# A change to a kernel

A Trainium2 kernel in raw Bass. Each change is traced through the code before it is run; then its result is given, and at the end why.

## The inputs

From the reference program:

~~~python
D_MODEL = 1024
BATCH = 1
SEQ = 256
DEPTH = 1
N_HEADS = 8
N_KV = 2
HEAD_DIM = 64
HPG = N_HEADS // N_KV
NSA_WIDTH = N_HEADS * HEAD_DIM
KV_WIDTH = N_KV * HEAD_DIM
ROPE_DIM = HEAD_DIM // 4
ROPE_THETA = 500000.0
CMP_BLOCK = 32
CMP_STRIDE = 16
SLC_BLOCK = 64
N_SLC = 16
WINDOW = 512
Q_BLOCK = 128
PHI_HIDDEN = 256
N_BRANCH = 3
LRU_WIDTH = D_MODEL
LRU_BLOCKS = 8
LRU_BD = LRU_WIDTH // LRU_BLOCKS
LRU_C = 8.0
CONV_W = 4
D_FF = 4 * D_MODEL
EPS = 1e-6
NEG = -1e30
FORCE_SCORE = 1e4
COL_WIDTHS = (NSA_WIDTH,) + (KV_WIDTH,) * 6 + (N_BRANCH * N_HEADS, LRU_WIDTH, LRU_WIDTH, 2 * D_MODEL)
IN_COLS = sum(COL_WIDTHS)
DEPTH_2 = 2
D_FF_2 = 2816
D_MIX = D_MODEL
N_KV_HEADS = 2
GROUP = N_HEADS // N_KV_HEADS
ATTN_W = N_HEADS * HEAD_DIM
KV_W = N_KV_HEADS * HEAD_DIM
CONV_CH = D_MIX - ATTN_W
CONV_WIDTH = 31
WINDOW_2 = 128
BLOCK = 128
ROT_DIM = HEAD_DIM // 4
PLE_DIM = 256
IN_W = ATTN_W + 2 * KV_W + 2 * CONV_CH
_drawn_inputs = setup_inputs
def setup_inputs(seed=0):
    out = dict(first_inputs(seed))
    for name, value in second_inputs(seed + 1).items():
        if name != "x":
            out[name + "_2"] = value
    return out
def setup_inputs(seed=0):
    import zlib
    import numpy as np
    out = dict(_drawn_inputs(seed))
    spreads = {}
    factors = {'norm1_w': 6.987,
     'q_norm_w': 8.0,
     'k_norm_w': 8.0,
     'phi_k_pos': 8.0,
     'phi_v_pos': 64.0,
     'conv_b': 3.979,
     'lru_ba': 22.187,
     'lru_bx': 8.0,
     'norm2_w': 3.159,
     'ffn1_norm_2': 8.0,
     'mix_norm_2': 3.561,
     'sinks_2': 44.008,
     'conv_ln_g_2': 37.936,
     'conv_ln_b_2': 43.544,
     'attn_out_norm_2': 46.048,
     'conv_out_norm_2': 48.432,
     'ffn2_norm_2': 8.0,
     'ple_norm_2': 59.728,
     'final_norm_2': 8.677,
     'conv_b_2': 8.0}
    for name, (base, spread) in spreads.items():
        noise = np.random.default_rng([zlib.crc32(name.encode()), seed]).standard_normal(out[name].shape)
        drawn = base * np.exp(spread * noise) if base else spread * noise
        out[name] = __import__('jax').numpy.asarray(drawn.astype(out[name].dtype))
    for name, factor in factors.items():
        out[name] = (out[name] * factor).astype(out[name].dtype)
    return out
~~~

## The kernel

This version passes the check below. Parts that the changes do not touch are left out, as marked.

~~~python
from contextlib import ExitStack
import numpy as np
import concourse.bass as bass
from concourse import mybir
F32 = mybir.dt.float32
F32R = mybir.dt.float32r
I32 = mybir.dt.int32
ALU = mybir.AluOpType
ACT = mybir.ActivationFunctionType
AX_X = mybir.AxisListType.X
P = 128
S = 256
TT = S // P
D = 1024
KD = D // P
COLS = 512
UNIT_K = 2
EPS = 1e-6
NEG = -1e30
HEADS, HD, KV = 8, 64, 2
PAIRS = HEADS // 2
ROT = HD // 4
# ... lines 23 to 25 left out
NCMP = (S - CMP_BLOCK) // CMP_STRIDE + 1
ROWS_C = KV * NCMP
KPHI = CMP_BLOCK * HD // P
PHI = 256
TAPS1 = 4
# ... lines 31 to 34 left out
LAYERS = 2
# ... lines 36 to 38 left out
CONV = 512
KC = CONV // P
QUAD = P // KC
TAP_PAIRS = (TAPS2 + 1) // 2
# ... lines 43 to 59 left out
class Count:
    def __init__(self, const, terms=()):
        self.const, self.terms = const, [t for t in terms if t[0] is not None and t[1]]
    def __add__(self, n):
        return Count(self.const + n, self.terms)
    def slot(self, n):
        assert all(c % n == 0 for _, c in self.terms)
        return self.const % n
    def lap(self, n):
        assert all(c % n == 0 for _, c in self.terms)
        return Count(self.const // n, [(r, c // n) for r, c in self.terms])
    def value(self, times=1):
        v = self.const * times
        for r, c in self.terms:
            v = r * (c * times) + v
        return v
def wait(eng, sem, count, times=1):
    v = count.value(times)
    if not isinstance(v, int) or v > 0:
        eng.wait_ge(sem, v)
# ... lines 80 to 95 left out
U = units_of(KD)
# ... lines 97 to 107 left out
N_UNITS = dict(_U1 + _U2)
# ... lines 109 to 118 left out
HI_TURNS = Plan([("norm1", 4), ("nsa", 2), ("merged", 4), ("norm2", 4), ("ff", 2 * NF), ("norm_in", 2)],
# ... lines 120 to 125 left out
RSTD = Plan([("norm1", 1), ("norm2", 1)], [("La_norm", 1), ("Lmix", 1), ("Lb_norm", 1)])
ROOTS = Plan([("norm1", 1), ("qk", 1), ("kc", 1), ("lru", 2), ("norm2", 1)],
# ... lines 128 to 130 left out
SCORES = Plan([("vec", 3), ("hid", 1), ("slc", 3), ("win", 3)],
              [("Latt", 3), ("Lsum", 3)])
OUTS = Plan([("vec", 2)], [])
# ... lines 134 to 136 left out
class Chain:
    def __init__(self, eng, sem):
        self.eng, self.sem, self.n = eng, sem, 0
    def note(self, ins):
        self.n += 1
        ins.then_inc(self.sem, 1)
        return Count(self.n)
    def after(self, count):
        wait(self.eng, self.sem, count)
    def link(self, ins):
        self.after(self.note(ins))
def joint_heads(m):
    return (HEADS, P) if m == 0 else (HEADS // KV, S)
def constants():
# ... lines 151 to 167 left out
    c[:ROWS_C, C_ROPEC:C_ROPEC + 2 * ROT] = np.tile(rope(ends), (KV, 1))
    c[:, C_INV:C_INV + HALF] = inv
    for head in range(HEADS):
        for n in range(NCMP):
            c[(head // (HEADS // KV)) * NCMP + n, C_SEL + head * NCMP + n] = 1.0
# ... lines 173 to 175 left out
def build(nc, a, consts, out, layers=LAYERS):
    ctx = ExitStack()
    with ctx:
        def sb(name, shape, dt=F32, stack=ctx):
            return stack.enter_context(nc.sbuf_tensor(name, shape, dt))
# ... lines 181 to 194 left out
        vec2 = sb("vec2", [P, LAYERS + 1, NV2])
        taps2 = sb("taps2", [P, LAYERS, 2 * KC * TAP_PAIRS])
        sinks = sb("sinks", [P, LAYERS, HEADS])
# ... lines 198 to 206 left out
        stage = sb("stage", [P, STAGE, UNIT_K, COLS])
        w_hi = sb("w_hi", [P, SPLIT, UNIT_K, COLS], F32R)
        w_lo = sb("w_lo", [P, SPLIT, UNIT_K, COLS], F32R)
        x_hi = sb("x_hi", [P, KD, S], F32R)
        x_lo = sb("x_lo", [P, KD, S], F32R)
# ... lines 212 to 214 left out
        x_rt, th, raw1, raw2, rawt, gate, x2_hi, x2_lo, diag = overlay(
            ctx, [("x_rt", [P, KD, TAPS1 - 1 + S]), ("th", [P, KD // 2, S])],
            [("raw1", [NV1, P]), ("raw2", [LAYERS * NV2, P]), ("rawt", [TAPS2 * KC, LAYERS, P])],
            [("gate", [P, 4, TT, COLS])], [("x2_hi", [P, KD, S], F32R), ("x2_lo", [P, KD, S], F32R)],
            [("diag", [P, 2 * KC, PAIRS_PE, QUAD])])
        attn, mixer, mix2, mlp, lay = ExitStack(), ExitStack(), ExitStack(), ExitStack(), ExitStack()
        qk, kd, sm, p_t = overlay(
            attn, [("qk", [P, TT, 12, HD]), ("kd", [P, TT, 4, 2, HD])],
# ... lines 223 to 228 left out
        mx, negm, den, coef = (sb(name, [P, 2, HEADS], stack=attn) for name in ("mx", "negm", "den", "coef"))
        mixo, z = overlay(attn, [("mixo", [P, TT, 512])], [("z", [P, 4, S])])
        gy = sb("gy", [P, TT, D], stack=mixer)
        lru_r, lru_i, lru_hi, lru_lo, zj_hi, zj_lo = overlay(
            mixer, [("lru_r", [P, KD, S]), ("lru_i", [P, KD, S])],
            [("lru_hi", [P, KD, S], F32R), ("lru_lo", [P, KD, S], F32R)],
            [("zj_hi", [P, 2, KPHI, ROWS_C], F32R), ("zj_lo", [P, 2, KPHI, ROWS_C], F32R)])
        w_gates, nsa_hi, nsa_lo = overlay(
            mixer, [("w_gates", [P, 2, KD, P])], [("nsa_hi", [P, 4, S], F32R), ("nsa_lo", [P, 4, S], F32R)])
        cd, xc = overlay(mixer, [("cd", [P, TT, 4, 2, HD])], [("xc", [P, KD, S])])
        zj, pc, pc_t = overlay(mixer, [("zj", [P, KPHI, KV, NCMP])],
                               [("pc", [P, TT, HEADS, NCMP]), ("pc_t", [HEADS * NCMP, S])])
        gsig = sb("gsig", [P, TT, 3, HEADS], stack=mixer)
        softp = sb("softp", [P, 9, KD], stack=mixer)
        qk_ss = sb("qk_ss", [P, TT * 12], stack=mixer)
        w_phi2 = sb("w_phi2", [P, 2, 2, HD], stack=mixer)
        ghid = sb("ghid", [ROWS_C, 2 * PHI], stack=mixer)
        ghid_t = sb("ghid_t", [P, 4, ROWS_C], stack=mixer)
        kvc = sb("kvc", [ROWS_C, 2, HD], stack=mixer)
# ... lines 248 to 255 stand in the diff
        mixer.close()
        attn.close()
        qk2 = sb("qk2", [P, TT, HEADS + KV, HD], stack=mix2)
        vv2 = sb("vv2", [P, TT, P], stack=mix2)
        kd2 = sb("kd2", [P, TT, KV, 2, HD], stack=mix2)
        qt2 = sb("qt2", [P, PAIRS, S], stack=mix2)
        kt2 = sb("kt2", [P, KV, S], stack=mix2)
# ... lines 263 to 265 left out
        y = sb("y", [P, KC, S], stack=mix2)
        ropet2 = sb("ropet2", [P, TT, HEADS + KV, ROT], stack=mix2)
        mx2, negm2, dsum2, esink2 = (sb(name, [P, 2, HEADS], stack=mix2) for name in ("mx2", "negm2", "dsum2", "esink2"))
        coef2 = sb("coef2", [P, 2, HEADS], stack=mix2)
        u = sm2[:, 1, :].rearrange("p (t n) -> p t n", t=TT)
        y_late = pt2[:, :, :].rearrange("p s (n x) -> p (s n) x", x=S)
        ysq = sm2[:, 0, :].rearrange("p (n s) -> p n s", n=KC)
# ... lines 273 to 288 left out
        u_t = sb("u_t", [P, 2 * KC, TAPS2 - 1 + S], stack=lay)
# ... lines 290 to 296 left out
        pair = ctx.enter_context(nc.psum_tensor("pair", [P, 2, 512], F32))
        score, outp = pair[:, 0, :], pair[:, 1, :]
        s_x = [sem(f"s_x{c}") for c in range(2)]
# ... lines 300 to 304 left out
        s_small = sem("s_small")
# ... lines 306 to 311 left out
        unit_used = sem("unit_used")
# ... lines 313 to 316 left out
        score_done, score_free = sem("score_done"), sem("score_free")
        out_done, out_free = sem("out_done"), sem("out_free")
# ... lines 319 to 377 left out
        FIRST_COL = {"xr0": OFF_XR, "xr1": OFF_XR + COLS, "q": 0, "ks": OFF_KV, "kw": OFF_KW, "yr0": OFF_YR,
# ... lines 379 to 388 left out
        L_COL = {"Lkv": HEADS * HD, "Lca": HEADS * HD + 2 * KV * HD,
                 "Lcg": HEADS * HD + 2 * KV * HD + CONV}
        def width(name):
            return W_KW if name == "kw" else 2 * KV * HD if name == "Lkv" else PHI if name in phi1 else COLS
        def tiles_of(name):
            return 1 if name.startswith("Lple") else UNIT_K
# ... lines 395 to 405 left out
        def shifted_pair(k, c, i):
            quad = 2 * k + i
            dst = u_t[quad * QUAD:(quad + 1) * QUAD, c::KC, TAPS2 - 1 - i:TAPS2 - 1 - i + S]
# ... lines 409 to 411 left out
        def _(sp):
            def load(name, source, layer=None, step=None, per_step=0, k=0, units=None):
                for i in units if units is not None else range(N_UNITS[name]):
# ... lines 415 to 423 left out
            def x_half(c):
                cols = slice(c * COLS, (c + 1) * COLS)
                sp.dma_start(h[:, :, cols], a["x"][0].rearrange("(t p) n -> p t n", p=P)[:, :, cols]).then_inc(s_x[c], 16)
# ... lines 427 to 436 left out
            from_in("ks", [0])
            x_half(1)
            from_in("ks", range(1, U))
            from_in("q")
            sp.dma_start(ct[:, C_EARLY:], consts[:, C_EARLY:]).then_inc(s_table, 16)
            for l in range(LAYERS):
# ... lines 443 to 447 left out
            sp.dma_start(sinks[:, :, :], a["sinks_2"].partition_broadcast(P)).then_inc(s_vecs2, 16)
            for t in range(TT):
                sp.dma_start(pos_i[:, t:t + 1], a["positions_2"][0, t * P:(t + 1) * P].unsqueeze(1)).then_inc(s_vecs2, 16)
            for name in ["kw", "xr0", "phi_k", "xr1", "phi_v", "yr0", "yr1", "gm0", "gm1", "gm2", "gm3"]:
# ... lines 452 to 481 left out
                    load(f"Lgate{c}", of_layer(wpleg, layer, c * COLS), layer)
            for t in range(TT):
                sp.wait_ge(s_result[t], 1)
                sp.dma_start(out[0, t * P:(t + 1) * P, :], xs[:, t, :]).then_inc(s_out, 16)
# ... lines 486 to 501 stand in the diff
            for layer in range(layers):
                if layer:
                    wait(pool, turn_hi, HI_TURNS.at("Lp", 1, layer - 1))
                pool.dma_start(pcur[:, :, :], p_rows[:, layer * TT:(layer + 1) * TT, :]).then_inc(s_pcur, 16)
# ... lines 506 to 510 left out
                pool.dma_start(gn[:, :], a["ple_norm_2"][layer].partition_broadcast(P)).then_inc(s_late, 16)
            pool.wait_ge(s_emb, layers)
            pool.dma_start(gn[:, :], a["final_norm_2"].partition_broadcast(P)).then_inc(s_late, 16)
# ... lines 514 to 516 left out
        def _(act):
            def split(name, layer=None, step=None, per_step=0, k=0, units=None):
                for i in units if units is not None else range(N_UNITS[name]):
                    n = UNITS.at(name, i + k, layer, step, per_step)
                    wait(act, landed[n.slot(STAGE)], n.lap(STAGE) + 1, 16)
                    if n.const >= SPLIT:
                        wait(act, unit_used, n + (1 - SPLIT))
                    t, w = tiles_of(name), width(name)
                    act.activation(w_hi[:, n.slot(SPLIT), 0:t, 0:w], stage[:, n.slot(STAGE), 0:t, 0:w],
                                   ACT.Copy).then_inc(hi_done, 1)
            def chunk_done(name, layer=None, step=None, k=0):
                wait(act, unit_used, UNITS.at(name, k * N_UNITS[name] + N_UNITS[name], layer, step, 2 * N_UNITS[name]))
# ... lines 529 to 547 left out
            def rms_boundary(last, norm, dst, gain, first, residual, layer=None):
                n_last, a = N_UNITS[last], min(3, N_UNITS[last] // 2)
# ... lines 550 to 564 left out
            def norm_first(layer):
                for k in (0, 1):
                    name, n, of = norm_turn(layer, k)
                    turned_hi(x2_hi, name, n, vec2[:, layer, V2["ffn1"]:V2["ffn1"] + KD], of, at=2 * k)
# ... lines 569 to 588 left out
            def joint_exps(name, m, s, exps, neg, sums, layer=None, sink=None):
# ... lines 590 to 597 left out
                ins.then_inc(score_free, 1)
# ... lines 599 to 606 left out
            vector_rows(raw1, V1["norm1"], a["norm1_w"][0], s_norm)
# ... lines 608 to 610 left out
            act.dma_start(raw1[V1["conv_w"]:V1["conv_w"] + TAPS1 * KD, :],
                          a["conv_w"][0].rearrange("j (r p) -> (j r) p", p=P)).then_inc(s_const, 16)
            act.dma_start(raw1[V1["ba"]:V1["ba"] + KD, :], a["lru_ba"][0]).then_inc(s_const, 16)
            act.dma_start(raw1[V1["bx"]:V1["bx"] + KD, :], a["lru_bx"][0]).then_inc(s_const, 16)
            for name in ["k", "v"]:
                act.dma_start(raw1[V1["pos_" + name]:V1["pos_" + name] + KPHI, :],
# ... lines 617 to 630 stand in the diff
            root(stat[:, 0:TT], "norm1", bias=eps)
            split("q")
            act.wait_ge(s_lam, 1)
            act.activation(softp[:, 3, :], softp[:, 2, :], ACT.Exp).then_inc(s_elam, 1)
# ... lines 635 to 640 left out
            b = chunk_done("ks")
# ... lines 642 to 644 left out
            rows_scaled(lambda t: qk[:, t, HEADS:HEADS + KV, :], heads(b, 2 * P, 3 * P), ACT.Copy)
            rows_scaled(lambda t: vv[:, t, 0, :], lambda t: acc[b][:, t, 3 * P:], ACT.Copy).then_inc(acc_free[b], 1)
            split("kw")
            b = chunk_done("q")
            rows_scaled(lambda t: qk[:, t, 0:HEADS, :], heads(b, 0, COLS), ACT.Copy).then_inc(acc_free[b], 1)
# ... lines 650 to 664 left out
            def xr_in(k):
                turned_copy(x_rt[:, 2 * k:2 * k + 2, TAPS1 - 1:], f"xr{k // 2}", k % 2)
# ... lines 667 to 696 left out
            def gate_rows(c):
# ... lines 698 to 700 left out
                elif c == 2:
# ... lines 702 to 709 left out
            split("xr0", units=[0])
            zj_round(0)
            split("xr0", units=[1])
            zj_round(1)
            split("xr0", units=[2])
            b = chunk_done("kw")
            rows_scaled(lambda t: qk[:, t, HEADS + KV:, :], heads(b, 0, P), ACT.Copy)
# ... lines 717 to 719 left out
            split("xr0", units=[3])
            split("phi_k", units=range(0, 2))
            root(qk_ss[:, :], "qk", bias=eps)
# ... lines 723 to 739 left out
            evacuated(act, "kw")
# ... lines 741 to 750 left out
            wait(act, unit_used, UNITS.at("phi_v", units_of(KPHI)))
            act.activation(ghid[:, :], score[0:ROWS_C, :], ACT.Gelu_apprx_tanh).then_inc(score_free, 1)
# ... lines 753 to 757 left out
            act.activation(ghid_t[:, :, :],
                           turn[n.slot(2)][:, 0:4 * ROWS_C].rearrange("p (k s) -> p k s", k=4),
# ... lines 760 to 762 left out
            root(kcr[:, ROT:ROT + 1], "kc", bias=eps[0:ROWS_C, :])
# ... lines 764 to 793 left out
            act.activation(pc_t[:, :], turn[n.slot(2)][0:HEADS * NCMP, 0:S], ACT.Copy).then_inc(turn_free[n.slot(2)], 1)
# ... lines 795 to 915 left out
            for layer in range(layers):
# ... lines 917 to 929 left out
                rows_scaled(lambda t: qk2[:, t, 0:HEADS, :], heads(bq, 0, COLS), ACT.Copy, "q").then_inc(acc_free[bq], 1)
# ... lines 931 to 933 left out
                rows_scaled(lambda t: qk2[:, t, HEADS:HEADS + KV, :], heads(bk, 0, P), ACT.Copy).then_inc(s_krows, 1)
# ... lines 935 to 974 left out
                wait(act, s_conv, Count(1, [(layer, 1)]))
# ... lines 976 to 979 left out
                wait(act, score_free, SCORES.at("Lsum", 1, layer))
                act.activation(ysq[:, :, :], y[:, :, :], ACT.Square).then_inc(s_ysq, 1)
                wait(act, score_done, SCORES.at("Lsum", 2, layer))
                act.activation(sig[:, 0, 0:S], score[:, 0:S], ACT.Sqrt, bias=eps).then_inc(score_free, 1)
# ... lines 984 to 987 left out
                wait(act, s_yn, Count(1, [(layer, 1)]))
                for n in range(KC + 1):
                    if n < KC:
                        act.activation(y[:, n, :], y[:, n, :], ACT.Silu, scale=vec2[:, layer, V2["ln_g"] + n:V2["ln_g"] + n + 1],
                                       bias=vec2[:, layer, V2["ln_b"] + n:V2["ln_b"] + n + 1]).then_inc(s_silu, 1)
                    if n > 0:
                        wait(act, s_silu, Count(n, [(layer, KC)]))
                        act.activation(x_hi[:, 4 + n - 1, :], y[:, n - 1, :], ACT.Copy,
                                       scale=vec2[:, layer, V2["conv"] + n - 1:V2["conv"] + n]).then_inc(s_convhi, 1)
                act.activation(ysq[:, :, :], y[:, :, :], ACT.Square).then_inc(s_ysq, 1)
                embedding_squares(1)
                wait(act, score_done, SCORES.at("Lsum", 3, layer))
                act.activation(stat[:, STATS["conv"]:STATS["conv"] + TT], score[:, 0:TT], ACT.Sqrt,
                               bias=eps).then_inc(score_free, 1)
# ... lines 1002 to 1034 left out
        def _(dve):
            chain = Chain(dve, dve_chain)
            link, note, after = chain.link, chain.note, chain.after
            def split(name, layer=None, step=None, per_step=0, k=0, units=None):
                for i in units if units is not None else range(N_UNITS[name]):
                    n = UNITS.at(name, i + k, layer, step, per_step)
                    wait(dve, hi_done, n + 1)
                    t, w = tiles_of(name), width(name)
                    dve.tensor_tensor(w_lo[:, n.slot(SPLIT), 0:t, 0:w], stage[:, n.slot(STAGE), 0:t, 0:w],
                                      w_hi[:, n.slot(SPLIT), 0:t, 0:w].bitcast(F32), ALU.subtract).then_inc(lo_done, 1)
            def chunk_done(name, layer=None):
                wait(dve, unit_used, UNITS.at(name, N_UNITS[name], layer))
# ... lines 1047 to 1057 left out
            def rms_boundary(parts, norm, hi, lo, gain, first, layer=None, at=None, before=lambda: None):
                n_last, a = N_UNITS[parts[1]], min(3, N_UNITS[parts[1]] // 2)
# ... lines 1060 to 1091 left out
            def norm_first(layer):
                for k in (0, 1):
                    name, n, of = norm_turn(layer, k)
                    turned_lo(x2_hi, x2_lo, name, n, vec2[:, layer, V2["ffn1"]:V2["ffn1"] + KD], of, at=2 * k)
# ... lines 1096 to 1107 left out
            def rotate(x, table, tmp, x1_x2, between=lambda i: None):
                lo, hi = x1_x2
                dve.tensor_tensor(tmp[0], hi, table(2), ALU.mult)
                done = note(dve.tensor_tensor(tmp[1], lo, table(3), ALU.mult))
# ... lines 1112 to 1114 left out
                done = note(dve.tensor_tensor(hi, hi, table(1), ALU.mult))
# ... lines 1116 to 1119 left out
            def rotate_heads(first, end, table, qk=qk, ropet=ropet, between=lambda i: None):
                x, heads = qk[:, :, first:end, :], end - first
                def part(i):
                    return table[:, :, i * HALF:(i + 1) * HALF].unsqueeze(2).to_broadcast([P, TT, heads, HALF])
                return rotate(x, part, [ropet[:, :, first:end, 0:HALF], ropet[:, :, first:end, HALF:ROT]],
                              (x[:, :, :, 0:HALF], x[:, :, :, HALF:ROT]), between)
            def joint_maxima(name, m, s, top, neg, layer=None, sink=None, of_sink=None):
                heads_in, w = joint_heads(m)
                wait(dve, score_done, SCORES.at(name, m + 1, layer))
# ... lines 1129 to 1134 left out
            def joint_factors(name, m, s, sums, factors, layer=None, of_sink=None, gates=None):
                heads_in = joint_heads(m)[0]
                sums, factors = sums[:, s, 0:heads_in], factors[:, s, 0:heads_in]
                wait(dve, score_free, SCORES.at(name, m + 1, layer))
# ... lines 1139 to 1144 left out
            def joint_output(name, m, s, factors, mixed, i=None, layer=None, tmp=None):
# ... lines 1146 to 1148 left out
                if m == 0:
                    o = mixed[:, 0, :].rearrange("p (n i d) -> p i n d", i=2, d=HD)[:, i, :, :]
                    res, out = (x.rearrange("p (n d) -> p n d", d=HD) for x in (bank, bank if tmp is None else tmp))
                    f = factors[:, s, i * PAIRS:(i + 1) * PAIRS].unsqueeze(2).to_broadcast([P, PAIRS, HD])
                else:
                    o = mixed[:, 1, (m - 1) * S:m * S].rearrange("p (n i d) -> p i n d", i=2, d=HD)
                    res, out = (x.rearrange("p (i n d) -> p i n d", i=2, d=HD) for x in (bank, bank if tmp is None else tmp))
                    f = factors[:, s, 0:PAIRS].rearrange("p (i n) -> p i n", i=2).unsqueeze(3).to_broadcast(
# ... lines 1157 to 1161 left out
            def vector_in(k, plan, done, free, bank, dst, cols):
                wait(dve, done, plan.at("vec", k + 1))
                dve.tensor_copy(dst, bank[:, 0:cols]).then_inc(free, 1)
                wait(dve, free, plan.at("vec", k + 1))
# ... lines 1166 to 1177 stand in the diff
            lam = vec1[:, V1["lam"]:V1["lam"] + KD]
            dve.scalar_tensor_tensor(softp[:, 2, :], lam, -1.0, lam, ALU.mult, ALU.min).then_inc(s_lam, 1)
            split("q")
            dve.wait_ge(s_elam, 1)
# ... lines 1182 to 1186 left out
            link(dve.tensor_scalar(s, z2, 1.0 / 19, None, ALU.mult))
            for odd in range(17, 1, -2):
                link(dve.scalar_tensor_tensor(s, s, 1.0 / odd, z2, ALU.add, ALU.mult))
            link(dve.scalar_tensor_tensor(s, s, 1.0, z1, ALU.add, ALU.mult))
# ... lines 1191 to 1202 stand in the diff
                    dve.wait_ge(s_zjlo, 1)
                zi = z[:, 2 * i:2 * i + 2, :]
                src = bass.AP(zi.tensor, zi.offset, [zi.ap[0], [2, KPHI], [S, KV], [CMP_STRIDE, NCMP]])
                pos = vec1[:, V1["pos_" + "kv"[i]]:V1["pos_" + "kv"[i]] + KPHI]
                dve.tensor_tensor(zj[:, :, :, :], src, pos.unsqueeze(2).unsqueeze(3).to_broadcast([P, KPHI, KV, NCMP]),
# ... lines 1208 to 1216 left out
            def conv_tap(j, i):
# ... lines 1218 to 1222 left out
                for f in lru_half(i):
                    wj = vec1[:, V1["conv_w"] + j * KD + f:V1["conv_w"] + j * KD + f + 1]
                    if j == 0:
                        ins = dve.tensor_scalar(xc[:, f, :], x_rt[:, f, 0:S], wj,
                                                vec1[:, V1["conv_b"] + f:V1["conv_b"] + f + 1], ALU.mult, ALU.add)
                    else:
                        ins = dve.scalar_tensor_tensor(xc[:, f, :], x_rt[:, f, j:j + S], wj, xc[:, f, :], ALU.mult, ALU.add)
                if j < TAPS1 - 1:
                    tap_done[j, i] = note(ins)
# ... lines 1232 to 1263 left out
            def slc_gates(m):
                return gsig[:, 0, 1, :] if m == 0 else gsig[:, 1, 1, (m - 1) * PAIRS:m * PAIRS]
            def win_gates(m):
                return gsig[:, 0, 2, :] if m == 0 else gsig[:, 1, 2, (m - 1) * PAIRS:m * PAIRS]
# ... lines 1268 to 1279 stand in the diff
            heads = qk[:, :, :, :].rearrange("p t n d -> p (t n) d")
            ss = qk_ss[:, :]
            squared = note(dve.scalar_tensor_tensor(sq, qk_flat, 1.0 / HD, qk_flat, ALU.mult, ALU.mult))
            split("xr0", units=[3])
# ... lines 1284 to 1286 left out
            split("phi_k", units=range(0, 2))
            wait(dve, s_roots, ROOTS.at("qk", 1))
            link(dve.reciprocal(ss, ss))
            ssq = ss.rearrange("p (t n) -> p t n", t=TT)[:, :, 0:HEADS]
            link(dve.tensor_scalar(ssq, ssq, HD ** -0.5, None, ALU.mult))
# ... lines 1292 to 1300 stand in the diff
                split("phi_k", units=[6 + i])
                if i == 1:
                    split("xr1", units=[0])
            rotate_heads(0, 12, ct[:, C_ROPE:C_ROPE + TT * 2 * ROT].rearrange("p (t r) -> p t r", t=TT),
                         between=beside_rotation).then_inc(s_qk, 1)
            dve.wait_ge(s_qk, 1)
            for i in range(2):
                ins = dve.tensor_copy(kd[:, :, :, i, :], qk[:, :, HEADS:, :])
# ... lines 1309 to 1327 left out
            dve.tensor_copy(kvc[:, :, :], turn[n.slot(2)][0:ROWS_C, 0:2 * HD].rearrange("p (i d) -> p i d", i=2)).then_inc(
                turn_free[n.slot(2)], 1)
            turn_read(dve, "kvc", 0)
            kc, rt = kvc[:, 0, :], kcr[:, ROT:ROT + 1]
            link(dve.scalar_tensor_tensor(kcs[:, :], kc, 1.0 / HD, kc, ALU.mult, ALU.mult))
            dve.tensor_reduce(rt, kcs[:, :], AX_X, ALU.add).then_inc(s_sums, 1)
# ... lines 1334 to 1336 left out
            wait(dve, turn_done, n + 1)
            dve.tensor_tensor(vb[:, :, :], turn[n.slot(2)][0:HEADS * NCMP, 0:HD].unsqueeze(1).to_broadcast([HEADS * NCMP, HEADS, HD]),
                              ct[0:HEADS * NCMP, C_SELM:C_SELM + HEADS].unsqueeze(2).to_broadcast([HEADS * NCMP, HEADS, HD]),
                              ALU.mult).then_inc(turn_free[n.slot(2)], 1)
            split("yr1", units=[1])
# ... lines 1342 to 1348 stand in the diff
                ins = dve.tensor_copy(kcd[:, i, :], kc)
            ins.then_inc(s_kcd, 1)
            for i in range(2):
                joint_output("slc", 0, 0, coef, mixo, i)
            split("yr1", units=[2])
            joint_maxima("slc", 1, 1, mx, negm)
            dve.wait_ge(s_zero, 1)
            n = TURNS.at("kc")
            wait(dve, turn_done, n + 1)
            for i in range(2):
                ins = dve.tensor_copy(kb[i * HD:(i + 1) * HD, :, i, :],
                                      turn[n.slot(2)][i * HD:(i + 1) * HD, 0:ROWS_C].rearrange("p (g n) -> p g n", g=KV))
# ... lines 1361 to 1366 left out
            for t in range(TT):
                ins = dve.tensor_tensor(pc[:, t, :, :], bank[:, t * HEADS * NCMP:(t + 1) * HEADS * NCMP].rearrange("p (h n) -> p h n", n=NCMP),
                                        mask[:, t, :].unsqueeze(1).to_broadcast([P, HEADS, NCMP]), ALU.add)
# ... lines 1370 to 1374 left out
            dve.tensor_tensor(pcf, pcf, pmx.unsqueeze(2).to_broadcast([P, TT * HEADS, NCMP]), ALU.subtract).then_inc(s_pcm, 1)
# ... lines 1376 to 1387 left out
            dve.tensor_tensor(pcf, pcf, pco.unsqueeze(2).to_broadcast([P, TT * HEADS, NCMP]), ALU.mult).then_inc(s_pcw, 1)
# ... lines 1389 to 1461 left out
            for k in range(2):
                turned_lo(x_hi, x_lo, "merged", k)
# ... lines 1464 to 1467 left out
            for k in range(2, 4):
                turned_lo(x_hi, x_lo, "merged", k)
# ... lines 1470 to 1550 left out
            for layer in range(layers):
# ... lines 1552 to 1557 left out
                def diagonals(i):
                    if i == U:
                        wait(dve, unit_used, UNITS.at(f"La_up{UPS - 1}", U, layer))
# ... lines 1561 to 1580 left out
                rotate_heads(0, HEADS, rope2, qk2, ropet2).then_inc(s_qk, 1)
                split("Lcg", layer, units=range(2))
                wait(dve, s_krows, Count(1, [(layer, 1)]))
                rotate_heads(HEADS, HEADS + KV, rope2, qk2, ropet2).then_inc(s_qk, 1)
                wait(dve, s_qk, Count(3, [(layer, 2)]))
# ... lines 1586 to 1615 left out
                for k in range(2):
# ... lines 1617 to 1623 left out
                    wait(dve, s_shifted, Count(k + 1, [(layer, 2)]))
# ... lines 1625 to 1634 left out
                for half in range(2):
                    for j in range(PAIRS_PE, TAP_PAIRS - 1):
                        link(late_pair(half, j))
                    late_pair(half, TAP_PAIRS - 1).then_inc(s_late_taps, 1)
# ... lines 1639 to 1643 left out
                wait(dve, s_conv, Count(1, [(layer, 1)]))
# ... lines 1645 to 1650 left out
                wait(dve, score_done, SCORES.at("Lsum", 1, layer))
                dve.scalar_tensor_tensor(y[:, :, :], score[:, 0:S].unsqueeze(1).to_broadcast(over), -1.0, y[:, :, :],
                                         ALU.mult, ALU.add).then_inc(score_free, 1)
                split("Lout_a1", layer, units=range(1, 2))
                wait(dve, score_free, SCORES.at("Lsum", 2, layer))
                link(dve.reciprocal(rs, rs))
                dve.tensor_tensor(y[:, :, :], y[:, :, :], rs.unsqueeze(1).to_broadcast(over), ALU.mult).then_inc(s_yn, 1)
                wait(dve, s_rattn, Count(1, [(layer, 1)]))
# ... lines 1659 to 1662 left out
                for n in range(KC):
                    wait(dve, s_convhi, Count(n + 1, [(layer, KC)]))
                    dve.scalar_tensor_tensor(x_lo[:, 4 + n, :], y[:, n, :], vec2[:, layer, V2["conv"] + n:V2["conv"] + n + 1],
                                             x_hi[:, 4 + n, :].bitcast(F32), ALU.mult, ALU.subtract).then_inc(s_convlo, 1)
                add_residual("Lout_a1", 1, stat[:, at:at + TT], layer)
                def conv_factors():
                    at = STATS["conv"]
                    wait(dve, score_free, SCORES.at("Lsum", 3, layer))
# ... lines 1671 to 1674 left out
                wait(dve, s_ple, Count(4, [(layer, 4)]))
# ... lines 1676 to 1693 left out
                for k in (0, 1):
                    turned_lo(x_hi, x_lo, "Lraw", k, None, layer)
                split("Lb_dn1", layer, units=range(6, N_UNITS["Lb_dn1"]))
# ... lines 1697 to 1699 left out
                for k in (2, 3):
                    turned_lo(x_hi, x_lo, "Lraw", k, None, layer)
# ... lines 1702 to 1705 left out
                def gated_residual(cols, k):
                    wait(dve, s_sigs, Count(k + 1, [(layer, 3)]))
# ... lines 1708 to 1710 left out
                def normed(cols):
                    return dve.tensor_tensor(xs[:, :, cols], h[:, :, cols],
                                             gn[:, cols].unsqueeze(1).to_broadcast([P, TT, cols.stop - cols.start]),
# ... lines 1714 to 1741 left out
        def _(pe):
            def chunk(name, hi, lo, layer=None, step=None, k=0, ready=lambda kt: None, bank=None,
                      units=None):
                c = CHUNKS.at(name, k, layer, step, 2) if bank is None else None
                w, tiles = width(name), tiles_of(name)
                if bank is None and c.const >= 2 and (units is None or 0 in units):
                    wait(pe, acc_free[c.slot(2)], c.lap(2))
                last = N_UNITS[name] * tiles - 1
                for i in range(N_UNITS[name]) if units is None else units:
                    n = UNITS.at(name, i + k * N_UNITS[name], layer, step, 2 * N_UNITS[name])
                    wait(pe, lo_done, n + 1)
                    for q in range(tiles):
                        kt = i * tiles + q
                        ready(kt)
                        wh, wl = w_hi[:, n.slot(SPLIT), q, 0:w], w_lo[:, n.slot(SPLIT), q, 0:w]
                        for t in range(TT if bank is None else 1):
                            if bank is None:
                                dst = acc[c.slot(2)][:, t, 0:w]
                                xh, xl = hi[:, kt, t * P:(t + 1) * P], lo[:, kt, t * P:(t + 1) * P]
                            else:
                                dst, xh, xl = bank, hi[:, kt, :], lo[:, kt, :]
                            pe.matmul(dst, xh, wh, start=kt == 0, stop=False)
                            pe.matmul(dst, xh, wl, start=False, stop=False)
                            mm = pe.matmul(dst, xl, wh, start=False, stop=kt == last)
                    mm.then_inc(unit_used, 1)
            def turned(name, k, pieces, layer=None, step=None, per_step=0):
                n = TURNS.at(name, k, layer, step, per_step)
                if n.const >= 2:
                    wait(pe, turn_free[n.slot(2)], n.lap(2))
                at = 0
                for src in pieces:
                    rows_in, cols_in = src.shape
                    mm = pe.transpose(turn[n.slot(2)][0:cols_in, at:at + rows_in], src, ident[0:rows_in, 0:rows_in])
                    at += rows_in
                mm.then_inc(turn_done, 1)
            def pieces(src, k):
                return [src[:, t, f * P:(f + 1) * P] for f in (2 * k, 2 * k + 1) for t in range(TT)]
            def turn_rows(name, src, count, layer=None):
                for k in range(count):
                    turned(name, k, pieces(src, k), layer)
            def free(plan, sem_free, name, k, layer=None):
                wait(pe, sem_free, plan.at(name, k, layer))
            def joint_scores(name, m, q, keys, kbase, mask, layer=None):
                t, (heads_in, w) = min(m, 1), joint_heads(m)
                per = heads_in // 2
                free(SCORES, score_free, name, m, layer)
                for i in range(2):
                    pe.matmul(pair[:, i, :], ident_r[:, :],
                              masks[:, mask, S - w:S].unsqueeze(1).to_broadcast([P, per, w]), start=True, stop=False)
# ... lines 1791 to 1796 left out
                mm.then_inc(score_done, 1)
            def joint_turns(name, m, s, exps, layer=None):
                wait(pe, score_free, SCORES.at(name, m + 1, layer))
                for i in range(2):
                    turned(f"{name}{m}t", i, [exps[:, s, (4 * i + k) * P:(4 * i + k + 1) * P] for k in range(4)], layer)
# ... lines 1802 to 1814 left out
            def keep_warm(times):
                for _ in range(times):
                    pe.transpose(outp[:, 0:P], ident, ident)
            pe.wait_ge(s_ident, 16)
            pe.wait_ge(s_norm, 16)
            pe.transpose(score[:, 0:KD], raw1[0:KD, :], ident[0:KD, 0:KD]).then_inc(score_done, 1)
# ... lines 1821 to 1832 stand in the diff
                if kt % 2 == 0:
                    turn_read(pe, "norm1", kt // 2)
            chunk("ks", x_hi, x_lo, ready=beside_first)
            chunk("q", x_hi, x_lo)
            evacuated(pe, "ks")
            turn_rows("z", cd[:, :, :, :, :].rearrange("p t b i d -> p t (b i d)"), 2)
            pe.wait_ge(s_vecs2, 16 * (9 * LAYERS + 1 + TT))
            pe.transpose(outp[:, 0:LAYERS * NV2], raw2[:, :], ident[0:LAYERS * NV2, 0:LAYERS * NV2]).then_inc(out_done, 1)
            def taps_by_quad(bank, l):
                rows_t = TAPS2 * KC
                for quad in range(KC):
                    first = quad % 2 * KC + quad // 2 * 2
                    for n in range(2 * KC):
                        mm = pe.matmul(bank[quad * QUAD:(quad + 1) * QUAD, n * TAP_PAIRS:(n + 1) * TAP_PAIRS],
                                       rawt[:, l, n % KC * QUAD:(n % KC + 1) * QUAD],
                                       ident[0:rows_t, first + n // KC::2 * KC], start=True, stop=True)
                return mm
# ... lines 1850 to 1858 stand in the diff
                    pe.wait_ge(s_zjlo, i + 1)
                chunk(name, zj_hi[:, i, :, :], zj_lo[:, i, :, :], bank=score[0:ROWS_C, i * PHI:(i + 1) * PHI], units=units)
            def fill(name, units):
                chunk(name, x_hi, x_lo, units=units)
            def next_turn(name, k=0):
# ... lines 1864 to 1876 left out
            def scores_of(name, m):
                joint_scores(name, m, q_t, k_t, KV * branch_of(name), 0)
# ... lines 1879 to 1883 left out
            free(SCORES, score_free, "hid", 0)
            phi_units("phi_k", range(0, 2))
            evacuated(pe, "xr0")
            turned("xr0", 0, pieces(gy, 0))
            phi_units("phi_k", [2])
            turned("xr0", 1, pieces(gy, 1))
            phi_units("phi_k", range(3, 8))
            fill("xr1", [0])
            pe.wait_ge(s_qk, 1)
            turn_rows("q", qk[:, :, 0:HEADS, :].rearrange("p t n d -> p t (n d)"), 2)
            fill("xr1", [1])
# ... lines 1895 to 1901 stand in the diff
            phi_units("phi_v", range(1, 4))
            evacuated(pe, "xr1")
            turned("xr1", 0, pieces(gy, 2))
            phi_units("phi_v", [4])
            turned("xr1", 1, pieces(gy, 3))
# ... lines 1907 to 1910 left out
            wait(pe, score_free, SCORES.at("hid", 1))
            pe.sem_inc(score_done, 1)
# ... lines 1913 to 1915 left out
            wait(pe, out_free, OUTS.at("vec", 2))
            scores_of("slc", 0)
            turned("hid", 0, [ghid[:, i * P:(i + 1) * P] for i in range(4)])
# ... lines 1919 to 1921 left out
            for i in range(2):
                for m in range(2):
                    mm = pe.matmul(bank[0:ROWS_C, i * HD:(i + 1) * HD], ghid_t[:, 2 * i + m, :], w_phi2[:, i, m, :],
# ... lines 1925 to 1929 left out
            pe.matmul(next_turn("vb")[0:HEADS * NCMP, 0:HD], ct[0:ROWS_C, C_SEL:C_SEL + HEADS * NCMP], kvc[:, 1, :],
# ... lines 1931 to 1937 left out
            turned("kc", 0, [kcd[:, :, :].rearrange("p i d -> p (i d)")])
            fill("yr1", [1])
            turn_read(pe, "kc", 0)
            bank = next_turn("cmps")
            for t in range(TT):
                for p in range(PAIRS):
                    at = t * HEADS * NCMP + p * 2 * NCMP
                    mm = pe.matmul(bank[:, at:at + 2 * NCMP], q_t[:, p, t * P:(t + 1) * P],
                                   kb[:, p // KV, :, :].rearrange("p i n -> p (i n)"), start=True, stop=True)
# ... lines 1947 to 1967 left out
            turned("pc", 0, [pc[:, t, :, :].rearrange("p h n -> p (h n)") for t in range(TT)])
# ... lines 1969 to 1978 left out
            turned("yr", 0, pieces(gy, 0))
            fill("gm2", [0])
            turned("yr", 1, pieces(gy, 1))
            fill("gm2", range(1, 3))
            pe.wait_ge(s_gelu, 2)
            for k in range(2, 4):
                turned("yr", k, pieces(gy, k))
# ... lines 1986 to 1994 left out
            def attention_in(kt):
                if kt == 2 * UNIT_K:
                    pe.wait_ge(s_mixo, 1)
                    turn_rows("nsa", mixo, 2)
                if kt % UNIT_K == 0:
                    pe.wait_ge(s_lrulo, kt // UNIT_K + 1)
            def merged_first(kt):
                if kt == KD // 2:
                    pe.wait_ge(s_merged, 1)
                    for k in (0, 1):
                        turned("merged", k, pieces(merged, k))
            def merged_second(kt):
                if kt == 0:
                    turns_read(pe, "merged", 2)
                elif kt == UNIT_K:
                    pe.wait_ge(s_merged, 2)
                    for k in (2, 3):
                        turned("merged", k, pieces(merged, k))
                elif kt >= KD // 2 and kt % 2 == 0:
                    turn_read(pe, "merged", kt // 2)
            chunk("lru0", lru_hi, lru_lo, ready=attention_in)
            turns_read(pe, "nsa", 2)
            chunk("nsa0", nsa_hi, nsa_lo)
            chunk("lru1", lru_hi, lru_lo, ready=merged_first)
            chunk("nsa1", nsa_hi, nsa_lo)
            def first_half(name, residual, last, layer=None):
                def ready(kt):
                    if kt == UNIT_K * min(3, N_UNITS[last] // 2):
                        wait(pe, s_h, RESIDUAL.at(residual, 1, layer))
                        for k in (0, 1):
                            turned(name, k, pieces(h, k), layer)
                return ready
            def second_half(name, residual, layer=None, count=2):
                def ready(kt):
                    if kt == UNIT_K:
                        wait(pe, s_h, RESIDUAL.at(residual, count, layer))
                        for k in (2, 3):
                            turned(name, k, pieces(h, k), layer)
# ... lines 2033 to 2035 left out
            chunk("o0", x_hi, x_lo, ready=merged_second)
# ... lines 2037 to 2097 left out
            for layer in range(layers):
# ... lines 2099 to 2101 left out
                def embedding_in(kt):
                    mix_rest(kt)
                    if kt == KD - UNIT_K:
                        wait(pe, s_pcur, Count(1, [(layer, 1)]), 16)
# ... lines 2106 to 2114 left out
                def conv():
                    for half in range(2):
# ... lines 2117 to 2119 left out
                        wait(pe, s_late_taps, Count(half + 1, [(layer, 2)]))
# ... lines 2121 to 2125 left out
                def beside_gate(kt):
                    if kt == 1:
                        wait(pe, s_kd, Count(2, [(layer, 1)]))
# ... lines 2129 to 2148 left out
                wait(pe, s_qk, Count(2, [(layer, 2)]))
# ... lines 2150 to 2160 left out
                wait(pe, s_mixo, Count(2, [(layer, 1)]))
                turn_rows("Lmixed", mixo2, 2, layer)
                wait(pe, s_diag, Count(1, [(layer, 1)]))
                free(SCORES, score_free, "Lsum", 0, layer)
                conv()
                def feature_means(i, src):
# ... lines 2167 to 2169 left out
                    mm.then_inc(score_done, 1)
                pe.wait_ge(s_zero, 3)
                turns_read(pe, "Lmixed", 2, layer)
                def squares_mean(kt):
                    if kt == 1:
                        wait(pe, s_yin, Count(2, [(layer, 2)]))
                        feature_means(0, y)
                    elif kt == 3:
                        wait(pe, s_ysq, Count(1, [(layer, 2)]))
# ... lines 2179 to 2181 left out
                def row_means(kt):
                    wait(pe, s_convlo, Count(kt + 1, [(layer, KC)]))
                    if kt == UNIT_K:
                        wait(pe, s_ysq, Count(2, [(layer, 2)]))
# ... lines 2186 to 2190 left out
                        mm.then_inc(score_done, 1)
# ... lines 2192 to 2213 left out
~~~

## The check

Each version is built for the chip and then run in the instruction-level simulator with its race detector on. The run must end, and the outputs must be finite and agree with the reference within bounds. A version can fail by a data race, a semaphore race, a deadlock, NaN or inf, wrong values, a read of memory that it has not written, or a refusal by the build. The simulator fills memory that was never written with NaN and refuses most reads of bytes that still belong to an earlier tile. The race detector takes semaphore waits and drains, with what follows from them, as order. Queue order serves between TensorE's matmuls and transposes, except in the row-tile case below; on another engine it does not order a compute instruction's write after an earlier compute instruction's read, whatever the distance. It also counts as data races, when nothing orders them, two engines on one PSUM bank and 32-partition quadrant, reads included; two matmuls from different row tiles of one tiling mode into one bank and quadrant; and two Pool instructions in which different Q7 cores both read or both write the same 16 partitions, the cores being counted from each operand's start partition. A wait on an engine's compute instruction covers its earlier compute instructions. Most reads of SBUF or PSUM bytes last written under another tensor's name are refused, padding included.

## Change 1, to the kernel above

~~~diff
--- before.py
+++ after.py
@@ -248,8 +248,8 @@
         kcs = sb("kcs", [ROWS_C, HD], stack=mixer)
         kcd = sb("kcd", [ROWS_C, 2, HD], stack=mixer)
         kcr = sb("kcr", [ROWS_C, ROT + 1], stack=mixer)
-        knw = sb("knw", [P, HD], stack=mixer)
-        qkw = sb("qkw", [P, 12, HD], stack=mixer)
+        q_norm = sb("q_norm", [P, HD], stack=mixer)
+        k_norms = sb("k_norms", [P, 3, HD], stack=mixer)
         kb = sb("kb", [P, KV, 2, NCMP], stack=mixer)
         vb = sb("vb", [HEADS * NCMP, HEADS, HD], stack=mixer)
         pcs = sb("pcs", [P, 2, TT, HEADS], stack=mixer)
@@ -486,16 +486,14 @@
             sp.wait_ge(s_out, 16 * TT)
         @block.gpsimd
         def _(pool):
-            wait(pool, unit_used, Count(1))
+            wait(pool, unit_used, Count(N_UNITS["ks"]))
+            pool.dma_start(q_norm[:, :], a["q_norm_w"][0].partition_broadcast(P)).then_inc(s_small, 16)
+            pool.dma_start(k_norms[:, :, :], a["k_norm_w"][0].partition_broadcast(P)).then_inc(s_small, 16)
             for i in range(2):
                 w = a[["lru_wa", "lru_wx"][i]][0]
                 pool.dma_start(w_gates[:, i, :, :], w.rearrange("n d e -> d n e")).then_inc(s_small, 16)
                 w = a[["phi_k_w2", "phi_v_w2"][i]][0]
                 pool.dma_start(w_phi2[:, i, :, :], w.rearrange("(k p) d -> p k d", p=P)).then_inc(s_small, 16)
-            for i in range(12):
-                w = a["q_norm_w"][0] if i < HEADS else a["k_norm_w"][0, 1 + (i - HEADS) // KV]
-                pool.dma_start(qkw[:, i, :], w.partition_broadcast(P)).then_inc(s_small, 16)
-            pool.dma_start(knw[:, :], a["k_norm_w"][0, 0].partition_broadcast(P)).then_inc(s_small, 16)
             pool.memset(kb[:, :, :, :], 0.0).then_inc(s_zero, 1)
             wait(pool, s_h, RESIDUAL.at("d", 3))
             p_rows = a["p_2"].rearrange("l o (t p) n -> p (l o t) n", p=P)
@@ -617,14 +615,15 @@
                               a[f"phi_{name}_pos"][0].rearrange("(j l) d -> j (l d)", l=2)).then_inc(s_const, 16)
             act.wait_ge(s_ident, 16)
             act.activation(ident_r[:, :], ident, ACT.Copy)
+            split("ks", units=[0])
             act.wait_ge(s_vec, 1)
             gain = vec1[:, V1["norm1"]:V1["norm1"] + KD]
             for k in (0, 1):
                 turned_hi(x_hi, "norm1", k, gain)
-            split("ks", units=range(1))
+            split("ks", units=range(1, 3))
             for k in (2, 3):
                 turned_hi(x_hi, "norm1", k, gain)
-            split("ks", units=range(1, U))
+            split("ks", units=range(3, U))
             for c in range(2):
                 act.wait_ge(s_x[c], 16)
                 half_squares(c)
@@ -1166,12 +1165,12 @@
                 dve.sem_inc(s_vec, 1)
             vector_in(0, SCORES, score_done, score_free, score, vec1[:, 0:KD], KD)
             gain = vec1[:, V1["norm1"]:V1["norm1"] + KD]
+            split("ks", units=[0])
             for k in (0, 1):
                 turned_lo(x_hi, x_lo, "norm1", k, gain)
-            split("ks", units=range(1))
+            split("ks", units=range(1, 3))
             for k in (2, 3):
                 turned_lo(x_hi, x_lo, "norm1", k, gain)
-            split("ks", units=range(1, 3))
             vector_in(1, SCORES, score_done, score_free, score[:, KD:], vec1[:, KD:], NV1 - KD)
             split("ks", units=range(3, U))
             row_factors("norm1")
@@ -1191,12 +1190,9 @@
             link(dve.tensor_scalar(z1, lam, -8.0, 0.0, ALU.mult, ALU.max))
             link(dve.scalar_tensor_tensor(softp[:, 0, :], s, 16.0, z1, ALU.mult, ALU.add))
             dve.tensor_scalar(softp[:, 1, :], softp[:, 0, :], -1.0, None, ALU.mult).then_inc(s_soft, 1)
-            split("kw")
+            split("kw", units=range(2))
             vector_in(0, OUTS, out_done, out_free, outp, vec2[:, 0:LAYERS, :].rearrange("p l v -> p (l v)"), LAYERS * NV2)
-            vector_in(2, SCORES, score_done, score_free, score, taps2[:, 0, :], 2 * KC * TAP_PAIRS)
-            vector_in(1, OUTS, out_done, out_free, outp, taps2[:, 1, :], 2 * KC * TAP_PAIRS)
-            dve.memset(vec2[:, LAYERS, :], 0.0)
-            dve.memset(x_rt[:, :, 0:TAPS1 - 1], 0.0)
+            split("kw", units=range(2, U))
             def zj_sum(i):
                 turn_read(dve, "z", i)
                 if i == 1:
@@ -1268,12 +1264,16 @@
             zj_sum(0)
             zj_rest(0)
             split("xr0", units=[0])
+            vector_in(2, SCORES, score_done, score_free, score, taps2[:, 0, :], 2 * KC * TAP_PAIRS)
             zj_sum(1)
             zj_rest(1)
-            split("xr0", units=range(1, 3))
+            split("xr0", units=[1])
+            vector_in(1, OUTS, out_done, out_free, outp, taps2[:, 1, :], 2 * KC * TAP_PAIRS)
+            dve.memset(x_rt[:, :, 0:TAPS1 - 1], 0.0)
+            split("xr0", units=[2])
             for name in ["q", "ks", "kw"]:
                 evacuated(dve, name)
-            dve.wait_ge(s_small, 16 * 17)
+            dve.wait_ge(s_small, 16 * 6)
             dve.wait_ge(s_table, 16)
             turns_read(dve, "norm1", 4)
             qk_flat = qk[:, :, :, :].rearrange("p t n d -> p t (n d)")
@@ -1292,9 +1292,14 @@
             scaled = note(dve.tensor_tensor(heads, heads, ss.unsqueeze(2).to_broadcast([P, TT * 12, HD]), ALU.mult))
             split("phi_k", units=range(2, 4))
             after(scaled)
-            dve.tensor_tensor(qk[:, 0, :, :], qk[:, 0, :, :], qkw[:, :, :], ALU.mult)
+            q_heads = qk[:, :, 0:HEADS, :]
+            dve.tensor_tensor(q_heads, q_heads, q_norm[:, :].unsqueeze(1).unsqueeze(1).to_broadcast([P, TT, HEADS, HD]), ALU.mult)
             split("phi_k", units=[4])
-            weighted = note(dve.tensor_tensor(qk[:, 1, :, :], qk[:, 1, :, :], qkw[:, :, :], ALU.mult))
+            for i in range(2):
+                k_heads = qk[:, :, HEADS + KV * i:HEADS + KV * (i + 1), :]
+                ins = dve.tensor_tensor(k_heads, k_heads, k_norms[:, 1 + i:2 + i, :].unsqueeze(1).to_broadcast([P, TT, KV, HD]),
+                                        ALU.mult)
+            weighted = note(ins)
             split("phi_k", units=[5])
             after(weighted)
             def beside_rotation(i):
@@ -1342,7 +1347,7 @@
             conv_tap(3, 1)
             wait(dve, s_roots, ROOTS.at("kc", 1))
             link(dve.reciprocal(rt, rt))
-            link(dve.scalar_tensor_tensor(kc, kc, rt, knw[0:ROWS_C, :], ALU.mult, ALU.mult))
+            link(dve.scalar_tensor_tensor(kc, kc, rt, k_norms[0:ROWS_C, 0, :], ALU.mult, ALU.mult))
             link(rotate(kc, lambda i: ct[0:ROWS_C, C_ROPEC + i * HALF:C_ROPEC + (i + 1) * HALF],
                         [kcr[:, 0:HALF], kcr[:, HALF:ROT]], (kc[:, 0:HALF], kc[:, HALF:ROT])))
             for i in range(2):
@@ -1821,12 +1826,13 @@
             keep_warm(16)
             pe.wait_ge(s_x[0], 16)
             turn_rows("norm1", h, 2)
-            pe.wait_ge(s_x[1], 16)
-            for k in (2, 3):
-                turned("norm1", k, pieces(h, k))
-            keep_warm(8)
+            keep_warm(12)
             def beside_first(kt):
-                if kt == 2 * UNIT_K:
+                if kt == UNIT_K:
+                    pe.wait_ge(s_x[1], 16)
+                    for k in (2, 3):
+                        turned("norm1", k, pieces(h, k))
+                elif kt == 2 * UNIT_K:
                     pe.wait_ge(score_free, 1)
                     pe.wait_ge(s_const, 16 * 8)
                     pe.transpose(score[:, 0:NV1], raw1[:, :], ident[0:NV1, 0:NV1]).then_inc(score_done, 1)
@@ -1850,9 +1856,10 @@
             chunk("kw", x_hi, x_lo)
             pe.wait_ge(score_free, 2)
             taps_by_quad(score, 0).then_inc(score_done, 1)
+            chunk("xr0", x_hi, x_lo, units=[0])
             pe.wait_ge(out_free, 1)
             taps_by_quad(outp, 1).then_inc(out_done, 1)
-            chunk("xr0", x_hi, x_lo)
+            chunk("xr0", x_hi, x_lo, units=range(1, U))
             def phi_units(name, units):
                 i = list(phi1).index(name)
                 if 0 in units:
@@ -1895,7 +1902,7 @@
             pe.wait_ge(s_kd, 1)
             turn_rows("k", kd[:, :, :, :, :].rearrange("p t b i d -> p t (b i d)"), 2)
             fill("xr1", range(2, 4))
-            pe.wait_ge(s_small, 16 * 17)
+            pe.wait_ge(s_small, 16 * 6)
             lru_gate("i", 0)
             phi_units("phi_v", [0])
             lru_gate("i", 1)
~~~

### Trace

1. Hunks in order.
- SBUF names: `knw`, `qkw` become `q_norm` [P,64] and `k_norms` [P,3,64].
- Pool: the first wait goes from `Count(1)` to `Count(N_UNITS["ks"])`. Thirteen norm DMAs become two.
- ACT: `split("ks")` is reordered as unit 0, turns 0-1, units 1-2, turns 2-3, unit 3.
- DVE: the same order for `w_lo`.
- DVE: `kw` is split around `vector_in(0, OUTS…)`. The two tap copies and the `x_rt` memset move later, and `dve.memset(vec2[:, LAYERS, :], 0.0)` is dropped.
- DVE: the tap copies land between the xr0 splits; the `s_small` wait becomes 16*6.
- DVE: the head weights multiply through broadcasts, and `knw` becomes `k_norms[…, 0, :]`.
- PE: norm1 turns 2 and 3 move into `beside_first` at kt 2, xr0 is cut around the second tap group, and the `s_small` wait becomes 16*6.

2. SBUF. The old pair held 64 + 768 floats per partition; the new pair holds 64 + 192, so mixer shrinks by 2304 bytes. Tensors after it (`kb`, `vb`, `pcs`) move down, and `kb` and `vb` now share bytes with the end of `u_t`. Those belong to the layer phase, which follows the nsa, o and FFN chunks on PE. The first-block tensors have then had their consumers. The first write to `u_t` is left out; the printed order shows no new overlap in time.

3. `s_small` count. There are two norm DMAs, then two trips of `w_gates` and `w_phi2`: 2 + 4 = 6, each adding 16, so 96. DVE and PE both wait 16*6, the full total, so no subset of completions can satisfy either. The old total was 4 + 12 + 1 = 17, which agrees with the removed constant.

4. Pool start. `unit_used` reaches 4 when PE ends ks. Does ks need anything from Pool? Its printed waits are `s_ident`, `s_norm`, `s_x`, `score_free`, `s_const`, `lo_done` and turn reads. Their visible producers are DMAs from SP and ACT, or ACT and DVE instructions; the issuer of `s_ident` is left out. The `kb` memset's `s_zero` is consumed much later. No cycle is visible.

5. Head weights. Old index: heads 8, 9 took k norm 1 and heads 10, 11 took k norm 2. New: i=0 covers heads 8-9 with `k_norms[:, 1:2, :]`, and i=1 covers 10-11 with `2:3`. `q_norm` broadcasts to [P,2,8,64], matching `q_heads`. Three free dimensions on DVE already occur in `rotate_heads`, whose operands are [P,TT,heads,HALF]. All operands are SBUF starting at partition 0. The in-place multiplies follow `after(scaled)`; the last k multiply is noted, and `after(weighted)` covers the earlier two as well. `kc` takes row 0, the old `knw` row. DVE passed the `s_small` wait before all of these reads.

6. ks start, by hand. `vector_in(0)` on DVE needs only the first score transpose and then raises `s_vec`. ACT splits unit 0 without a slot wait and then waits `s_vec`. DVE waits `hi_done` 1 and raises `lo_done` to 1. PE enters ks at kt 0 with `turn_read` of turn 0, served by ACT and DVE; kt 1 adds nothing.

7. For i=1, PE waits `lo_done` 2 before `ready(2)`. ACT reaches units 1-2 after turns 0-1, which PE had already issued. Could ACT block on unit 2? Even if SPLIT were 2 it would need `unit_used` ≥ 1, which comes from PE's unit 0 and does not depend on turns 2-3. At kt 2 PE waits `s_x[1]` and `turn_free` lap 1 on both slots, freed by turns 0 and 1; it issues turns 2 and 3. At kt 4 the chain takes the `elif`: `score_free` ≥ 1 holds, the raw1 transpose is issued, then turn 2 is read. DVE does turns 2-3 before `vector_in(1)`, so both sides proceed. Turn order in the plan is unchanged, and turn and accumulator banks are different tensors.

8. kw. DVE splits units 0-1 and waits `out_done` 1. PE raises it after the q chunk and the z turns, before chunk kw. Formerly all of kw stood before this wait, so DVE demands less now. Units 2-3 follow; PE can take kw units 0-1 meanwhile.

9. Tap copies. PE: kw, `score_free` 2, taps into score, xr0 unit 0, `out_free` 1, taps into `outp`, xr0 units 1-3. DVE: xr0 unit 0 split, then S2 waiting `score_done` 3, which follows kw only. Next come zj 1, unit 1 split, O1 waiting `out_done` 2, which needs only unit 0 and O0. ACT's unit 1 split precedes `zj_round(1)` and its slot wait concerns kw units, or at worst completed ones. No loop closes. `free(… "hid", 0)` still waits for S2 before score is reused, and `OUTS.at("vec", 2)` still guards `outp`. The order S0, S1, O0, S2, O1 is unchanged, so `s_vec` values keep their meaning.

10. Split xr0 chunk. In the second call `0 in units` is false, so the `acc_free` wait is skipped; the first call made it. `start=kt == 0` occurs once, `last` is 7 in both calls, and the taps write `outp` only. The Trainium skill states that `first_mm` clears only its own bank, so the xr0 sum survives.

11. `x_rt` memset. It overlays the raw tensors. Does it overtake PE's reads of `rawt`? It follows O1, whose `out_done` wait covers the last taps and earlier PE reads. The Trainium skill says DVE program order does not secure a same-engine read after write; conv taps come after DVE's later chained waits, such as `link(dve.reciprocal(ss, ss))`, which cover the memset.

12. Dropped `vec2` memset. Row LAYERS = 2 now has no writer in the printed code. Who reads it? Printed readers index `vec2[:, layer, …]`, and `for layer in range(layers)` with `if layer:` is a Python loop giving 0 and 1. `norm_first(layer)` could read row 2 if called with layer+1 after the last layer; its call sites are left out. No printed line reads row 2, though the allocation keeps LAYERS + 1 rows.

13. Weighing. Counts, slots and head indices agree, and no cycle or unordered access was found. The riskiest new access is the later `x_rt` memset over raw bytes, closed by `wait(dve, done, plan.at("vec", k + 1))` in O1. The residual risk is an unseen read of `vec2` row 2, which would be a never-written read. The forecast is a pass.

Verdict before the run: it passes the check (chance of passing: 77 in 100).

### Result

The version passed the check. It also gave the right result on a Trainium2 chip.

## Why change 1 passed

A near version failed with a data race:

~~~text
RaceCondition: Single-core race (core 0)
READ(rawt) without proper synchronization with prior op WRITE(x_rt) which is DVE instruction #45, but this READ is only synchronized with DVE instructions through #43.
Prior Instruction I-3327 : DVE Memset out=[dt.float32@x_rt_set:[[2072, 128], [259, 8], [1, 3]]] mode=Const constant=0 
Current Instruction I-5619 :  PE Matmult wait:S[score_free]>=2 out=[dt.float32@pair_set:[[1024, 32], [1, 16]]] in=[dt.float32@ct_set:[[905, 124], [8, 16]], dt.float32@rawt_set:[[256, 124], [1, 32]]] start_tensor_calc=True stop_tensor_calc=True tile_size=(128, 32) tile_position=(0, 0) 
~~~

From that version to this one:

~~~diff
--- before.py
+++ after.py
@@ -1194,6 +1194,4 @@
             vector_in(0, OUTS, out_done, out_free, outp, vec2[:, 0:LAYERS, :].rearrange("p l v -> p (l v)"), LAYERS * NV2)
             split("kw", units=range(2, U))
-            dve.memset(vec2[:, LAYERS, :], 0.0)
-            dve.memset(x_rt[:, :, 0:TAPS1 - 1], 0.0)
             def zj_sum(i):
                 turn_read(dve, "z", i)
@@ -1272,4 +1270,5 @@
             split("xr0", units=[1])
             vector_in(1, OUTS, out_done, out_free, outp, taps2[:, 1, :], 2 * KC * TAP_PAIRS)
+            dve.memset(x_rt[:, :, 0:TAPS1 - 1], 0.0)
             split("xr0", units=[2])
             for name in ["q", "ks", "kw"]:
~~~

`x_rt` and the group `raw1`, `raw2`, `rawt` share bytes through `overlay`, so `dve.memset(x_rt[:, :, 0:TAPS1 - 1], 0.0)` may run only after PE has finished `taps_by_quad(score, 0)`, whose reads of `rawt` for the first layer it overlaps. That is the easiest place to break, because this change delays both tap copies on DVE.

In the near version the memset stayed near the kw splits while the tap copies moved later. Nothing then ordered it against PE's `rawt` reads: the message names the pair as DVE Memset on `x_rt` (I-3327) and PE Matmult on `rawt` (I-5619). The matmult waits `score_free` >= 2 and is ordered after DVE only through #43, while the memset is #45.

Here the memset follows `vector_in(1, OUTS, ...)`. Its `wait(dve, done, plan.at("vec", k + 1))` needs `out_done` 2, raised by the last matmul of `taps_by_quad(outp, 1)`. The `taps_by_quad(score, 0)` reads are earlier on PE, and a wait on an engine's compute instruction covers its earlier compute instructions. In the kernel before the change the memset likewise stood after both tap copies. The deciding rule comes from the check's wording and the code: an engine's write over another tensor's bytes needs semaphore waits or drains, or what follows from them, that order it after every read of those bytes.

The trace in hindsight. The forecast was right. Step 11 decided it: it asked whether the memset overtakes PE's `rawt` reads and closed that with the `out_done` wait in O1, the very order the near version lacked. Recounted: 576 floats saved are 2304 bytes, `s_small` reaches 96 from 6 DMAs, `last` is 7, and S2 and O1 wait for 3 and 2. Left-out lines carried part of step 2 (the first `u_t` write), step 4 (issuer of `s_ident`), step 11 (call sites of the conv taps) and step 12 (`norm_first` call sites). The pass settles the step 12 doubt for this run: no read of unwritten `vec2` row 2 was refused and no NaN appeared.

To carry over. When copies out of PSUM are moved later on an engine, check each write that stood after them for a reliance on their waits. A memset into bytes overlaid on the source buffer must stay behind the wait (or drain) that covers the last read of those bytes.
